# A change to a kernel

A Trainium2 kernel in raw Bass. Each change is traced through the code before it is run; then its result is given, and at the end why.

## The inputs

From the reference program:

~~~python
D_MODEL = 1024
BATCH = 1
SEQ = 256
DEPTH = 2
N_MIXERS = 3
GRID_W = 64
Q_BLOCK = 128
EPS = 1e-6
D_FF = 2816
FFN_RES = 0.5
DIFF_HEAD_DIM = 64
DIFF_HEADS = D_MODEL // (2 * DIFF_HEAD_DIM)
ROPE_THETA = 500000.0
ROPE_DIMS = DIFF_HEAD_DIM // 4
NA_HEAD_DIM = 64
NA_HEADS = D_MODEL // NA_HEAD_DIM
NA_WIN_H = 8
NA_WIN_W = 16
GQA_HEAD_DIM = 64
GQA_Q_HEADS = D_MODEL // GQA_HEAD_DIM
GQA_KV_HEADS = GQA_Q_HEADS // 4
AXIAL_THETA = 10000.0
N_A = len(range(0, DEPTH, N_MIXERS))
N_B = len(range(1, DEPTH, N_MIXERS))
N_C = len(range(2, DEPTH, N_MIXERS))
DEPTH_2 = 1
HEAD_DIM = 64
N_MOBA_HEADS = 8
N_FOX_HEADS = 8
MOBA_WIDTH = N_MOBA_HEADS * HEAD_DIM
FOX_WIDTH = N_FOX_HEADS * HEAD_DIM
MOBA_BLOCK = 256
MOBA_TOPK = 3
Q_CHUNK = 128
ROPE_DIM = HEAD_DIM // 4
D_FF_2 = 11 * D_MODEL // 4
CONV_WIDTH = 3
NORM_EPS = 1e-6
N_BRANCH = 2
NEG_INF = -1e30
IN_SPLITS = (MOBA_WIDTH, MOBA_WIDTH, MOBA_WIDTH, FOX_WIDTH, FOX_WIDTH, FOX_WIDTH, N_FOX_HEADS, N_BRANCH * D_MODEL)
def setup_inputs(seed=0):
    out = dict(first_inputs(seed))
    for name, value in second_inputs(seed + 1).items():
        if name != "x":
            out[name + "_2"] = value
    return out
def setup_inputs(seed=0):
    import zlib
    import numpy as np
    out = dict(_drawn_inputs(seed))
    spreads = {}
    factors = {'attn_norm_g_2': 8.0,
     'b_forget_2': 8.0,
     'b_gate_2': 5.538,
     'moba_q_norm_g_2': 8.0,
     'moba_k_norm_g_2': 8.0,
     'fox_q_norm_g_2': 8.0,
     'fox_k_norm_g_2': 8.0,
     'ffn_norm_g_2': 6.829,
     'ffn_conv_b_2': 8.0}
    for name, (base, spread) in spreads.items():
        noise = np.random.default_rng([zlib.crc32(name.encode()), seed]).standard_normal(out[name].shape)
        drawn = base * np.exp(spread * noise) if base else spread * noise
        out[name] = __import__('jax').numpy.asarray(drawn.astype(out[name].dtype))
    for name, factor in factors.items():
        out[name] = (out[name] * factor).astype(out[name].dtype)
    return out
~~~

## The kernel

This version passes the check below. Parts that the changes do not touch are left out, as marked.

~~~python
from contextlib import ExitStack
import concourse.bass as bass
from concourse import mybir
F32 = mybir.dt.float32
F32R = mybir.dt.float32r
ALU = mybir.AluOpType
ACT = mybir.ActivationFunctionType
AX_X = mybir.AxisListType.X
P = 128
S = 256
NT = S // P
D = 1024
# ... lines 13 to 18 left out
DMA2 = 32
# ... lines 20 to 37 left out
def build(nc, x, norm_g, ffn1_wg, ffn1_wu, ffn1_wd, ffn2_wg, ffn2_wu, ffn2_wd, diff_w_in, diff_w_out,
# ... lines 39 to 43 left out
    with ctx:
# ... lines 45 to 48 left out
        raw = sb("raw", [P, RING, 2, 512])
        whi = sb("whi", [P, RING, 2, 512], F32R)
# ... lines 51 to 126 left out
        ps = ctx.enter_context(nc.psum_tensor("ps", [P, 8, 512], F32))
        Y, Z = 0, 4
        scratch = nc.dram_tensor("rpb_scratch", (64, 508), F32, kind="Internal").ap()
        s_dma = [sem(f"unit_landed{i}") for i in range(RING)]
        s_hi = sem("hi_done")
# ... lines 132 to 226 left out
        def load(sp, n0, it, dsts_srcs):
            s = slot(n0)
            sp.wait_ge(s_lo, n0 + 1 + RING * it)
            for dst, src in dsts_srcs(raw[:, s]):
                sp.dma_start(dst, src).then_inc(s_dma[s], 16)
        def hi(act, n0, it=0):
            if isinstance(it, int) and n0 + RING * it >= N_UNITS:
                return
            s = slot(n0)
            act.wait_ge(s_dma[s], DMA2 * (n0 // RING + 1) + DMA2 * it)
            act.wait_ge(s_used, n0 + 1 + RING * it)
            nc.scalar.copy(whi[:, s], raw[:, s]).then_inc(s_hi, 1)
        def lo(dve, n0, it=0):
            if isinstance(it, int) and n0 + RING * it >= N_UNITS:
                return
            s = slot(n0)
            dve.wait_ge(s_hi, n0 + 1 + RING * it)
            nc.vector.tensor_tensor(wlo[:, s], raw[:, s], whi[:, s].bitcast(F32), ALU.subtract).then_inc(s_lo, 1)
        def mm3(outs, ahi, alo, s, i, start, stop):
            last = None
            for t in range(NT):
                c = slice(t * P, (t + 1) * P)
                nc.tensor.matmul(outs[t], ahi[:, c], whi[:, s, i], start=start, stop=False)
                nc.tensor.matmul(outs[t], ahi[:, c], wlo[:, s, i], start=False, stop=False)
                last = nc.tensor.matmul(outs[t], alo[:, c], whi[:, s, i], start=False, stop=stop)
            return last
        def rounded_first(pe, r, ins, s):
            pe.wait_ge(s_xh, XB[r] + 1)
            for i, (k, outs, start) in enumerate(ins):
                for t in range(NT):
                    c = slice(t * P, (t + 1) * P)
                    nc.tensor.matmul(outs[t], xhi[:, k, c], whi[:, s, i], start=start, stop=False)
                    nc.tensor.matmul(outs[t], xhi[:, k, c], wlo[:, s, i], start=False, stop=False)
            pe.wait_ge(s_xl, XB[r] + 1)
            for i, (k, outs, start) in enumerate(ins):
                for t in range(NT):
                    last = nc.tensor.matmul(outs[t], xlo[:, k, t * P:(t + 1) * P], whi[:, s, i], start=False, stop=False)
            last.then_inc(s_used, 1)
        def rounded_part(pe, n0, r, j, t):
            s, c, o = slot(n0 + j), slice(t * P, (t + 1) * P), ps[:, Y + t]
            pe.wait_ge(s_hi, n0 + j + 1)
            pe.wait_ge(s_xh, XB[r] + 4 * t + j + 1)
            for i in range(2):
                nc.tensor.matmul(o, xhi[:, 2 * j + i, c], whi[:, s, i], start=j == 0 and i == 0, stop=False)
# ... lines 271 to 273 left out
        def rest_part(pe, n0, r, j, t):
            s, c, o = slot(n0 + j), slice(t * P, (t + 1) * P), ps[:, Y + t]
            pe.wait_ge(s_xl, XB[r] + 4 * t + j + 1)
            for i in range(2):
                last = nc.tensor.matmul(o, xlo[:, 2 * j + i, c], whi[:, s, i], start=False, stop=j == UP - 1 and i == 1)
# ... lines 279 to 305 left out
        def first_of_all(pe, n0, mid):
            def rounded(j, t, part):
                s, c, o = slot(n0 + j), slice(t * P, (t + 1) * P), ps[:, Y + t]
                if part is whi:
                    pe.wait_ge(s_hi, n0 + j + 1)
# ... lines 311 to 313 left out
                for i in range(2):
                    nc.tensor.matmul(o, xhi[:, 2 * j + i, c], part[:, s, i], start=part is whi and j == 0 and i == 0, stop=False)
            rounded(0, 0, whi)
            rounded(0, 0, wlo)
            rest_part(pe, n0, 0, 0, 0)
            rounded(1, 0, whi)
# ... lines 320 to 322 left out
            rounded(0, 1, whi)
            rounded(1, 1, whi)
# ... lines 325 to 327 left out
            rounded(2, 0, whi)
# ... lines 329 to 332 left out
            rounded(2, 1, whi)
            rounded(2, 0, wlo)
            rounded(2, 1, wlo)
            rounded(3, 0, whi)
            rounded(3, 1, whi)
# ... lines 338 to 342 left out
        def held_rows(pe, units, base, r):
            for t in range(NT):
                c = slice(t * P, (t + 1) * P)
                for u, (n0, ahi, alo, ready) in enumerate(units):
# ... lines 347 to 353 left out
                    for i in range(2):
                        o = ps[:, base + 2 * t + i]
                        nc.tensor.matmul(o, ahi[:, c], whi[:, s, i], start=False, stop=False)
                        nc.tensor.matmul(o, ahi[:, c], wlo[:, s, i], start=False, stop=False)
                        last = nc.tensor.matmul(o, alo[:, c], whi[:, s, i], start=False, stop=end)
# ... lines 359 to 375 left out
        def last_rows(pe, n0, acts, base, ready=None):
            for u in range(2):
                pe.wait_ge(s_lo, RING + n0 + u + 1)
            for idx, u in ((0, 0), (1, 0), (0, 1), (1, 1), (2, 0), (2, 1), (3, 0), (3, 1)):
# ... lines 380 to 385 left out
                nc.tensor.matmul(o, ahi[:, c], whi[:, w, i], start=False, stop=False)
                nc.tensor.matmul(o, ahi[:, c], wlo[:, w, i], start=False, stop=False)
                last = nc.tensor.matmul(o, alo[:, c], whi[:, w, i], start=False, stop=u == 1)
# ... lines 389 to 397 left out
        def keep_warm(pe, count, out_):
            for _ in range(count):
                nc.tensor.matmul(out_, ident, ident, start=True, stop=True)
# ... lines 401 to 494 left out
        def next_dve(dve, r, gain, last):
# ... lines 496 to 498 left out
            for j in range(2):
                lo(dve, last - 1 + j + RING)
        def post_dve(dve, steps, q, last, r, gain):
            dve.wait_ge(s_gp, 16 * (q + 1))
            for t in range(NT):
# ... lines 504 to 511 left out
                if t == 0:
                    lo(dve, last - 2 + RING)
# ... lines 514 to 542 left out
        def gate_up(pe, n0, it, units=range(UP)):
            for j in units:
                col_unit(pe, n0 + j, it, j, [Z, Z + 1])
        def ffn_pe_with(pe, f, n0, r, turn, early=False, nr=None, mid=None):
# ... lines 547 to 576 left out
            keep_warm(pe, 6, ps[:, Z, 0:P])
# ... lines 578 to 634 left out
        def ffn_dve(dve, f, n0):
# ... lines 636 to 657 left out
            lo(dve, n0 + RING)
            gated(0, Y)
            for j in range(1, UP):
                lo(dve, n0 + RING + j)
            hidden(0, 0)
            hidden(0, 1)
            def body(it):
                for j in range(3):
                    lo(dve, n0 + RING + 4 + j, it)
                gated(it + 1)
                lo(dve, n0 + RING + 7, it)
                if not isinstance(it, int):
                    dve.wait_ge(s_hc, 2 * b + 2 * (it + 1) + 2)
                    turn_blocks(it + 1, range(2))
                    lo(dve, n0 + RING + 8, it)
                    turn_blocks(it + 1, range(2, 4))
                    lo(dve, n0 + RING + 9, it)
# ... lines 675 to 679 left out
                lo(dve, n0 + RING + 8, it)
# ... lines 681 to 710 left out
        def tops_dve(dve, n0, units=range(UP)):
            for j in units:
                lo(dve, n0 + RING + j)
# ... lines 714 to 734 left out
        def part_quarter(pe, n0, r, u, at):
# ... lines 736 to 739 left out
            nc.tensor.matmul(o, xhi[:, k, c], whi[:, s, i], start=k == 0, stop=False)
            nc.tensor.matmul(o, xhi[:, k, c], wlo[:, s, i], start=False, stop=False)
            last = nc.tensor.matmul(o, xlo[:, k, c], whi[:, s, i], start=False, stop=False)
# ... lines 743 to 1215 left out
        def conv_ffn_dve(dve, steps):
# ... lines 1217 to 1240 left out
            for j in range(4):
                lo(dve, n0 + RING + j)
# ... lines 1243 to 1245 left out
            def body(it):
                for j in range(3):
                    lo(dve, n0 + RING + 4 + j, it)
# ... lines 1249 to 1255 left out
                lo(dve, n0 + RING + 7, it)
                if not isinstance(it, int):
                    lo(dve, n0 + RING + 8, it)
                conv(it + 1)
                if not isinstance(it, int):
                    lo(dve, n0 + RING + 9, it)
# ... lines 1262 to 1264 left out
                for j in range(2):
                    hidden(it + 1, j)
                    lo(dve, n0 + RING + 8 + j, it)
# ... lines 1268 to 1318 left out
        def _(pool):
            steps = Steps(pool, s_p)
            pool.dma_start(rowsB[B_ATTN:B_ATTN + 8], attn_norm_g_2.rearrange("a (k c) -> (a k) c", c=P)).then_inc(s_rowsB, 16)
            pool.dma_start(rowsB[B_FFN:B_FFN + 8], ffn_norm_g_2.rearrange("a (k c) -> (a k) c", c=P)).then_inc(s_rowsB, 16)
            pool.dma_start(rowsB[B_SUB:B_SUB + 1], diff_subln).then_inc(s_rowsB, 16)
            pool.dma_start(rowsB[B_CONV:B_CONV + 66], ffn_conv_w_2.rearrange("a j (k c) -> (a j k) c", c=P)).then_inc(s_rowsB, 16)
            pool.dma_start(rowsB[B_CONV + 66:B_CONV + 88], ffn_conv_b_2.rearrange("a (k c) -> (a k) c", c=P)).then_inc(s_rowsB, 16)
            nc.gpsimd.memset(nh[:], -0.5).then_inc(s_nh, 1)
            pool.wait_ge(s_nh, 1)
            pre_pool(pool, steps, 0)
            pool.dma_start(cst[:, P:], const_pack[:, P:C_END]).then_inc(s_cst2, 16)
            nc.gpsimd.memset(pad, MASKED).then_inc(s_pad, 1)
            pool.wait_ge(s_pad, 1)
            for r in range(GR):
                src = bass.AP(na_rpb.tensor, (7 - r) * 31, [[15 * 31, NAH], [31, GR], [1, 31]])
                pool.dma_start(pad[r::GR, :, 48:79], src).then_inc(s_rp, 16)
            pool.wait_ge(s_rp, 16 * GR)
            nc.gpsimd.tensor_copy(padx.rearrange("p (x j) -> p j x", j=4), pad).then_inc(s_ilv, 1)
            pool.wait_ge(s_ilv, 1)
            pool.dma_start(scratch, padx).then_inc(s_scr, 16)
            pool.dma_start(win, const_pack[:, C_WIN:C_ALL].rearrange("p (w k) -> p w k", w=4)).then_inc(s_win, 16)
            pool.wait_ge(s_scr, 16)
            for i in range(64):
                w, cc = i // 16, i % 16
                if i % 8 == 0:
                    pool.wait_ge(s_ht, i // 8 + 1)
                src = bass.AP(scratch.tensor, 4 * (NW[w] // 4 - 16 * w - cc + GW - 1), [[508, 8], [8 * 508, 8], [1, P]])
                pool.dma_start(nab[cc::16, :, w], src).then_inc(s_nab, 16)
            pool.dma_start(lamv[:].rearrange("p a c -> p (a c)"), diff_lambda.rearrange("a b c -> a (b c)").broadcast_to([P, 4 * HD])).then_inc(s_lam, 16)
            for i, g in enumerate((moba_q_norm_g_2, moba_k_norm_g_2, fox_q_norm_g_2, fox_k_norm_g_2)):
                pool.dma_start(qkg[:, i], g.broadcast_to([P, HD])).then_inc(s_b2, 16)
            pool.dma_start(bfg[:], b_forget_2.broadcast_to([P, 8])).then_inc(s_b2, 16)
            pool.dma_start(wf[:], w_in_2[0, :, 3072:3080].rearrange("(k p) c -> p k c", p=P)).then_inc(s_wf, 16)
            post_pool(pool, steps, 0, 0.5)
            pre_pool(pool, steps, 1)
            zero_pool(pool, 0, 1)
            for g in range(4):
                pool.wait_ge(s_ss, g + 1)
                c = slice(4 * (g // 2), 4 * (g // 2) + 4)
                rstd(steps, ro[:, g % 2, c], sso[:, g % 2, c], P).then_inc(s_ro, 1)
            post_pool(pool, steps, 1, 1.0)
            pre_pool(pool, steps, 2)
            pool.wait_ge(s_nab, 16 * 64)
            pool.wait_ge(s_win, 16)
            for i in range(NAP):
                pool.wait_ge(s_used, used(n["f1"] + 3 * i))
                v = nab[:, i // 2, 2 * (i % 2):2 * (i % 2) + 2]
                nc.gpsimd.tensor_tensor(v, v, win[:, 2 * (i % 2):2 * (i % 2) + 2], ALU.add).then_inc(s_nar, 1)
            post_pool(pool, steps, 2, 0.5)
            pre_pool(pool, steps, 3)
            post_pool(pool, steps, 3, 0.5)
            pre_pool(pool, steps, 4)
            pool.wait_ge(s_rx, 5)
            nc.gpsimd.memset(qB[0:HD, :, :, HD:P], 0.0).then_inc(s_kz, 1)
            nc.gpsimd.memset(qB[HD:P, :, :, 0:HD], 0.0).then_inc(s_kz, 1)
            q_move_pool(pool)
            for half in range(2):
                na_values(pool, half, 1)
            post_pool(pool, steps, 4, 1.0)
            pre_pool(pool, steps, 5)
            post_pool(pool, steps, 5, 0.5)
            pool.dma_start(bgate, b_gate_2.rearrange("a b c -> a (b c)").broadcast_to([P, 2 * D])).then_inc(s_aux2, 16)
            pre_pool(pool, steps, 6)
            zero_pool(pool, 2, 6)
            nc.gpsimd.memset(lf4, 0.0).then_inc(s_one, 1)
            pool.wait_ge(s_one, 1)
            nc.gpsimd.memset(cL[HD:P].bitcast(F32), 1.0).then_inc(s_one, 1)
            pool.wait_ge(s_one, 2)
            nc.gpsimd.memset(cB[0:HD], 1.0).then_inc(s_one, 1)
            pool.wait_ge(s_one, 3)
            for t in range(NT):
                pool.wait_ge(s_ss, 4 + 2 * (t + 1))
                rstd(steps, ro[:, t], sso[:, t], HD).then_inc(s_ro, 1)
            pre_pool(pool, steps, 7)
            conv_ffn_pool(pool)
        @block.scalar
        def _(act):
            rows = norm_g.rearrange("i j (k c) -> (i j k) c", c=P)
            act.dma_start(rowsA[0:KT], rows[0:KT]).then_inc(s_rows, 16)
            act.dma_start(rowsA[KT:], rows[KT:]).then_inc(s_rowsA, 16)
# ... lines 1399 to 1407 stand in the diff
            split_act(act, 0, gainA(0, 0), 1, 1)
            hi(act, 3)
            act.wait_ge(s_gT, 2)
            nc.scalar.copy(gA[:, KT:], ps[:, Y + 2, KT:96])
            nc.scalar.copy(gB[:], ps[:, Y + 2, P:P + B_END]).then_inc(s_gev, 1)
            for s in s_x:
                act.wait_ge(s, 16)
            hi(act, 4)
            for t in range(NT):
                pre_act(act, 0, t)
            hi(act, 5)
            ffn_act(act, 0, n["f0"], 0)
            post_act(act, 0, 1, n["f0"] + 65, 0.5, 1, gainA(0, 2), 1)
            def na_qkv_act(n0, r):
                for e in range(4):
                    tops_act(act, n0 + UP * e)
                    evac_act(act, 1, n0, e, r, IN_ORDER)
                tops_act(act, n0 + UP * 4, range(2))
                na_k_act(act)
                tops_act(act, n0 + UP * 4, range(2, UP))
                evac_act(act, 1, n0, 4, r, IN_ORDER)
                hi(act, n0 + UP * 5 + RING)
                def between(i):
                    if i == 8:
                        evac_act(act, 1, n0, 5, r, IN_ORDER)
                    if i in (2, 4, 7):
                        hi(act, n0 + UP * 5 + RING + (2, 4, 7).index(i) + 1)
                    if i in (14, 18):
                        hi(act, n["out1"] + RING + i // 18)
                return between
            def qkv_act(m, n0, r):
                for e in range(5):
                    tops_act(act, n0 + UP * e)
                    evac_act(act, m, n0, e, r, IN_ORDER)
                if m == 0:
                    act.wait_ge(s_scr, 16)
                qT_act(act, m)
                kT_act(act, m)
                tops_act(act, n0 + UP * 5, range(1))
                def between(i):
                    if i == 10:
                        evac_act(act, m, n0, 5, r, IN_ORDER)
                    if i in (2, 6, 10):
                        hi(act, n0 + UP * 5 + RING + 1 + i // 4)
                    if i == 16:
                        act.wait_ge(s_sub, 1)
                        out_act(act, 2, 0, Y, 2, gain_sub)
                return between
            act.wait_ge(s_lsum, 1)
            nc.scalar.activation(lam[:, 2:4], lam[:, 0:2], ACT.Exp).then_inc(s_lexp, 1)
            attn_act(act, 0, "diff", qkv_act(0, n["qkv0"], 1))
            for j in range(2):
                hi(act, n["out0"] + RING + j)
            out_act(act, 2, 1, Z, 1, gain_sub)
            for j in range(2, 5):
                hi(act, n["out0"] + RING + j)
            post_act(act, 1, 2, n["out0"] + 7, 1.0, 3, gainA(0, 4), 2)
            ffn_act(act, 1, n["f1"], 2)
            post_act(act, 2, 3, n["f1"] + 65, 0.5, 4, gainA(1, 0), 3)
            ffn_act(act, 2, n["f2"], 3)
            post_act(act, 3, 4, n["f2"] + 65, 0.5, 5, gainA(1, 2), 4)
            na_act(act, n["qkv1"], na_qkv_act(n["qkv1"], 4))
            for j in range(2, 5):
                hi(act, n["out1"] + RING + j)
            post_act(act, 4, 5, n["out1"] + 7, 1.0, 7, gainA(1, 4), 5)
            ffn_act(act, 3, n["f3"], 5)
            post_act(act, 5, 6, n["f3"] + 65, 0.5, 8, gainB(B_ATTN), 6)
            n0, ng = n["qkv2"], n["gates"]
            act.wait_ge(s_wf, 16)
            nc.scalar.copy(wfx[:, :, 0:8], wf[:]).then_inc(s_wfh, 1)
            for e in range(4):
                tops_act(act, n0 + UP * e)
                evac_act(act, 2, n0, e, 6, B2_ORDER)
            act.wait_ge(s_qa, 16)
            act.wait_ge(s_qv, 16)
            for k in range(4):
                if k == 3:
                    act.wait_ge(s_ss, 5)
                nc.scalar.activation(sq4[k], qkv[:, k // 2, (k % 2) * 1536:(k % 2) * 1536 + D],
                                     ACT.Square).then_inc(s_sq, 1)
            tops_act(act, n0 + UP * 4)
            evac_act(act, 2, n0, 4, 6, B2_ORDER)
            tops_act(act, n0 + UP * 5)
            evac_act(act, 2, n0, 5, 6, B2_ORDER)
            act.wait_ge(s_fv, 2)
            nc.scalar.activation(lf[:, 1], lf[:, 1], ACT.Exp, scale=-1.0).then_inc(s_fe, 1)
            act.wait_ge(s_fe, 1)
            nc.scalar.activation(lf[:, 1], lf[:, 1], ACT.Ln, bias=1.0).then_inc(s_fe, 1)
            tops_act(act, ng)
            act.wait_ge(s_fc, 1)
            nc.scalar.copy(cH, ps[:, Y, 0:S]).then_inc(s_fh, 1)
            tops_act(act, ng + UP)
            qT_act(act, 2)
            tops_act(act, ng + 2 * UP, range(2))
            kT_act(act, 2)
            tops_act(act, ng + 2 * UP, range(2, UP))
            tops_act(act, ng + 3 * UP, range(1))
            nb, no = n["bra"] + RING, n["out2"] + RING
            def between_act(i):
                if i in (2, 3, 5):
                    hi(act, ng + 3 * UP + RING + (i + 1) // 2)
                if i == 14:
                    out_act(act, 9, 0, Y, 2)
                if i == 17:
                    hi(act, nb)
            def sigmoid(g):
                nc.scalar.activation(gates[:, :, g * D:(g + 1) * D], gates[:, :, g * D:(g + 1) * D],
                                     ACT.Sigmoid).then_inc(s_sg, 1)
            attn_act(act, 2, "b2", between_act)
            act.wait_ge(s_g, 8)
            sigmoid(0)
            hi(act, nb + 1)
            out_act(act, 9, 1, Z, 1)
            hi(act, nb + 2)
            hi(act, nb + 3)
            sigmoid(1)
            hi(act, nb + 4)
            hi(act, nb + 5)
            out_act(act, 10, 0, Y, 2)
            hi(act, nb + 6)
            hi(act, nb + 7)
            hi(act, no)
            out_act(act, 10, 1, Z + 2, 1)
            for j in range(1, 6):
                hi(act, no + j)
            split_act(act, 11, gainB(B_FFN), 0, 0)
            next_act(act, 11, gainB(B_FFN), 7, n["out2"] + 7)
            conv_ffn_act(act)
        @block.vector
# ... lines 1537 to 1544 stand in the diff
            split_dve(dve, 0, gainA(0, 0), 1, 0)
            lo(dve, 2)
            split_dve(dve, 0, gainA(0, 0), 1, 1)
            lo(dve, 3)
            for i in range(4, RING):
                lo(dve, i)
            dve.wait_ge(s_gev, 2)
            dve.wait_ge(s_rx, 1)
            ffn_dve(dve, 0, n["f0"])
            post_dve(dve, steps, 0, n["f0"] + 65, 1, gainA(0, 2))
            def na_qkv_dve(n0, r):
                for e in range(4):
                    for j in range(UP):
                        tops_dve(dve, n0 + UP * e, range(j, j + 1))
                        if e == 2:
                            q_turn_dve(dve, j)
                    evac_dve(dve, 1, n0, e, r, IN_ORDER)
                tops_dve(dve, n0 + UP * 4, range(2))
                na_k_dve(dve)
                tops_dve(dve, n0 + UP * 4, range(2, UP))
                evac_dve(dve, 1, n0, 4, r, IN_ORDER)
                lo(dve, n0 + UP * 5 + RING)
                def between(i):
                    if i == 8:
                        evac_dve(dve, 1, n0, 5, r, IN_ORDER)
                    if i in (3, 5, 8):
                        lo(dve, n0 + UP * 5 + RING + (3, 5, 8).index(i) + 1)
                    if i in (15, 17):
                        lo(dve, n["out1"] + RING + i // 17)
                return between
            def qkv_dve(m, n0, r, rotate):
                for e in range(4):
                    tops_dve(dve, n0 + UP * e)
                    evac_dve(dve, m, n0, e, r, IN_ORDER)
                if rotate:
                    dve.wait_ge(s_qa, 6 * m + 4)
                    dve.wait_ge(s_qv, 6 * m + 4)
                    dve.wait_ge(s_scr, 16)
                    rope_dve(dve, steps, 0, 32)
                tops_dve(dve, n0 + UP * 4)
                evac_dve(dve, m, n0, 4, r, IN_ORDER)
                kT_dve(dve, m)
                tops_dve(dve, n0 + UP * 5, range(1))
                def between(i):
                    if i == 10:
                        evac_dve(dve, m, n0, 5, r, IN_ORDER)
                    if i in (3, 7, 11):
                        lo(dve, n0 + UP * 5 + RING + (i + 1) // 4)
                    if i == 17:
                        out_dve(dve, 2, 0, Y, 2, gain_sub)
                return between
            dve.wait_ge(s_lam, 16)
            steps.done(nc.vector.tensor_tensor(lamp[:], lamv[:].rearrange("p (a b) c -> p a b c", b=2)[:, :, 0],
                                               lamv[:].rearrange("p (a b) c -> p a b c", b=2)[:, :, 1], ALU.mult))
            nc.vector.tensor_reduce(lam[:, 0:2], lamp[:], AX_X, ALU.add).then_inc(s_lsum, 1)
            dve.wait_ge(s_lexp, 1)
            steps.done(nc.vector.tensor_tensor(lam[:, 5:6], lam[:, 3:4], lam[:, 2:3], ALU.subtract))
            steps.done(nc.vector.tensor_scalar(lam[:, 4:5], lam[:, 5:6], -LAM_INIT, None, ALU.add))
            dve.wait_ge(s_gev, 2)
            nc.vector.tensor_scalar(gB[:, B_SUB:B_SUB + 1], gB[:, B_SUB:B_SUB + 1], 1.0 - LAM_INIT, None,
                                    ALU.mult).then_inc(s_sub, 1)
            dve.wait_ge(s_cst2, 16)
            attn_dve(dve, steps, 0, "diff", qkv_dve(0, n["qkv0"], 1, True))
            lo(dve, n["out0"] + RING)
            out_dve(dve, 2, 1, Z, 1, gain_sub)
            for j in range(1, 5):
                lo(dve, n["out0"] + RING + j)
            post_dve(dve, steps, 1, n["out0"] + 7, 3, gainA(0, 4))
            dve.wait_ge(s_rx, 3)
            ffn_dve(dve, 1, n["f1"])
            post_dve(dve, steps, 2, n["f1"] + 65, 4, gainA(1, 0))
            dve.wait_ge(s_rx, 4)
            ffn_dve(dve, 2, n["f2"])
            post_dve(dve, steps, 3, n["f2"] + 65, 5, gainA(1, 2))
            between = na_qkv_dve(n["qkv1"], 4)
            dve.wait_ge(s_nar, NAP)
            na_dve(dve, steps, between)
            for j in range(2, 5):
                lo(dve, n["out1"] + RING + j)
            post_dve(dve, steps, 4, n["out1"] + 7, 7, gainA(1, 4))
# ... lines 1625 to 1666 left out
            nc.vector.tensor_scalar(lf[:, 2], lf[:, 0], 0.0, None, ALU.min).then_inc(s_fv, 1)
            dve.wait_ge(s_fv, 1)
            nc.vector.scalar_tensor_tensor(out=lf[:, 1], in0=lf[:, 2], scalar=-2.0, in1=lf[:, 0],
                                           op0=ALU.mult, op1=ALU.add).then_inc(s_fv, 1)
            head_scale(1)
            dve.wait_ge(s_fe, 2)
            dve.wait_ge(s_one, 3)
            nc.vector.tensor_tensor(lf4.rearrange("p t (g c) -> p t g c", g=4)[:, :, :, 0:8],
                                    lf[:, 2].unsqueeze(2).broadcast_to([P, NT, 4, 8]),
                                    lf[:, 1].unsqueeze(2).broadcast_to([P, NT, 4, 8]), ALU.subtract).then_inc(s_fv, 1)
            tops_dve(dve, ng)
            dve.wait_ge(s_aux2, 16)
            gate_logits(0)
            rope_dve(dve, steps, 0, 16)
            dve.wait_ge(s_fh, 1)
            steps.done(nc.vector.tensor_copy(cL[0:32], cH[0:32].bitcast(F32)))
            steps.done(nc.vector.tensor_tensor(cL[32:64], ps[32:64, Y, 0:S], cH[32:64].bitcast(F32), ALU.subtract))
            steps.done(nc.vector.tensor_scalar(cB[64:96], cH[64:96].bitcast(F32), -1.0, None, ALU.mult))
            nc.vector.tensor_tensor(cB[96:128], cH[96:128].bitcast(F32), ps[96:128, Y, 0:S], ALU.subtract).then_inc(s_fcv, 1)
            tops_dve(dve, ng + UP)
            gate_logits(1)
            tops_dve(dve, ng + 2 * UP, range(2))
            kT_dve(dve, 2)
            tops_dve(dve, ng + 2 * UP, range(2, 3))
            gate_logits(2)
            tops_dve(dve, ng + 2 * UP, range(3, UP))
            nb = n["bra"] + RING
            def between_dve(i):
                if i in (1, 3, 4, 9):
                    lo(dve, ng + 3 * UP + RING + (1, 3, 4, 9).index(i))
                if i == 5:
                    gate_logits(3)
                if i == 15:
                    out_dve(dve, 9, 0, Y, 2)
            def merged(half):
                for t in range(NT):
                    idx, c = 2 * half + t, slice(half * 512, (half + 1) * 512)
                    dve.wait_ge(s_used, used(n["brb"] + 2 * half + 1))
                    if idx >= 2:
                        dve.wait_ge(s_src, SB[10] + idx - 1)
                    steps.done(nc.vector.tensor_tensor(sqa[:, t * 512:(t + 1) * 512], gates[:, t, D + c.start:D + c.stop],
                                                       ps[:, (Z if half else Z + 2) + t], ALU.mult))
                    nc.vector.tensor_tensor(osb[:, t, c], osb[:, t, c], sqa[:, t * 512:(t + 1) * 512], ALU.add).then_inc(s_src, 1)
            attn_dve(dve, steps, 2, "b2", between_dve)
            lo(dve, nb)
            out_dve(dve, 9, 1, Z, 1)
            lo(dve, nb + 1)
            dve.wait_ge(s_used, used(n["bra"] + 3))
            dve.wait_ge(s_sg, 1)
            for t in range(NT):
                steps.done(nc.vector.tensor_tensor(osb[:, t], gates[:, t, 0:D], bank(Y + 2 * t), ALU.mult))
            lo(dve, nb + 2)
            lo(dve, nb + 3)
            dve.wait_ge(s_sg, 2)
            merged(0)
            lo(dve, nb + 4)
            out_dve(dve, 10, 0, Y, 2)
            lo(dve, nb + 5)
            merged(1)
            lo(dve, nb + 6)
            out_dve(dve, 10, 1, Z + 2, 1)
            lo(dve, nb + 7)
            for j in range(5):
                lo(dve, n["out2"] + RING + j)
            def first_tile():
                lo(dve, n["out2"] + RING + 5)
                split_dve(dve, 11, gainB(B_FFN), 0, 0)
            add_dve(dve, 7, n["out2"] + 7, first_tile)
            next_dve(dve, 11, gainB(B_FFN), n["out2"] + 7)
            conv_ffn_dve(dve, steps)
        @block.tensor
        def _(pe):
            pe.sem_inc(s_used, RING)
            pe.wait_ge(s_cst, 16)
            keep_warm(pe, 5, ps[:, Y + 3, 0:P])
            pe.wait_ge(s_rows, 16)
            nc.tensor.transpose(ps[:, Y + 2, 0:KT], rowsA[0:KT], ident[0:KT, 0:KT]).then_inc(s_gT, 1)
            def turn_rows():
                pe.wait_ge(s_rowsB, 80)
                pe.wait_ge(s_rowsA, 16)
# ... lines 1747 to 1754 stand in the diff
                for e in range(1, 5):
                    chunk_pe(pe, m, n0, e, range(UP))
                pe.wait_ge(s_qr, 1)
                pe.wait_ge(s_cst2, 16)
                pe.wait_ge(s_qa, 6 * m + 4)
                pe.wait_ge(s_qv, 6 * m + 4)
                qk_turn(pe, m, kind, 0)
                chunk_pe(pe, m, n0, 5, range(1))
                qk_turn(pe, m, kind, 1)
                no = n0 + 24
                def between(i):
                    if i == 1:
                        chunk_pe(pe, m, n0, 5, range(1, 2))
                    if i in (3, 5, 7, 9):
                        last_chunk_half(pe, n0 + UP * 5 + (i + 1) // 4 + 1, (i + 1) // 4 + 1, (i - 3) // 2 % 2, Z + 2, Z + 3)
                    if i == 15:
                        turn_out(pe, 2, o_sb, 0, Y, 2)
                    if i == 18:
                        part_unit(pe, no, 2, 0, 0, (Y, Y + 2))
                return between
            def na_qkv_pe(n0, r):
                first_chunk(pe, n0, r)
                for e in (1, 2):
                    chunk_pe(pe, 1, n0, e, range(UP))
                chunk_pe(pe, 1, n0, 3, range(UP))
                chunk_pe(pe, 1, n0, 4, range(2))
                pe.wait_ge(s_qa, 6 + 4)
                pe.wait_ge(s_qv, 6 + 4)
                qk_turn(pe, 1, "na", 1)
                chunk_pe(pe, 1, n0, 4, range(2, UP))
                pe.wait_ge(s_qtd, 1)
                pe.wait_ge(s_kta, 4 + 3)
                pe.wait_ge(s_ktv, 4 + 3)
                chunk_pe(pe, 1, n0, 5, range(1))
                def between(i):
                    if i in (0, 1, 2, 3, 5, 6):
                        at = i + 2 - i // 5
                        last_chunk_half(pe, n0 + UP * 5 + at // 2, at // 2, at % 2, Y, Y + 2)
                    if i == 10:
                        pe.wait_ge(s_qa, 12)
                        pe.wait_ge(s_qv, 12)
                    if 10 <= i < 18:
                        part_quarter(pe, n0 + 24, 6, (i - 10) // 4, (i - 10) % 4)
                return between
            def last_chunk_half(pe, n0, j, i, b0, b1):
                s = slot(n0)
                pe.wait_ge(s_lo, RING + n0 + 1)
                last = mm3([ps[:, b0], ps[:, b1]], xhi[:, 2 * j + i], xlo[:, 2 * j + i], s, i, False, j == UP - 1 and i == 1)
                if i == 1:
                    last.then_inc(s_used, 1)
            attn_pe(pe, 0, "diff", qkv_pe(0, n["qkv0"], 1, "diff"))
            part_unit(pe, n["out0"], 2, 1, 0, (Y, Y + 2))
            part_unit(pe, n["out0"], 2, 2, 0, (Y + 1, Y + 3))
            turn_out(pe, 2, o_sb, 1, Z, 1)
            part_unit(pe, n["out0"], 2, 3, 0, (Y + 1, Y + 3))
            end_rows(pe, n["out0"], 2, 3)
            ffn_pe(pe, 1, n["f1"], 3, 4)
            ffn_pe(pe, 2, n["f2"], 4, 5)
            na_pe(pe, na_qkv_pe(n["qkv1"], 5))
            part_unit(pe, n["out1"], 6, 2, 0, (Y + 1, Y + 3))
            part_unit(pe, n["out1"], 6, 3, 0, (Y + 1, Y + 3))
            end_rows(pe, n["out1"], 6, 7)
            ffn_pe(pe, 3, n["f3"], 7, 8)
            n0, ng = n["qkv2"], n["gates"]
            def gate_pe(c, units):
                if c < 2:
                    pe.wait_ge(s_qa, 17 + c)
                    pe.wait_ge(s_qv, 17 + c)
                else:
                    pe.wait_ge(s_g, 2 * (c - 1))
                for j in units:
                    col_unit(pe, ng + UP * c + j, 0, j, [Z + 2 * (c % 2), Z + 2 * (c % 2) + 1])
            def forget_logits(t):
                c = slice(t * P, (t + 1) * P)
                o = ps[:, Y, t * 16:t * 16 + 16]
                for k in range(KT):
                    nc.tensor.matmul(o, xhi[:, k, c], wfx[:, k], start=k == 0, stop=False)
                    ins = nc.tensor.matmul(o, xlo[:, k, c], wfx[:, k], start=False, stop=k == KT - 1)
                ins.then_inc(s_fz, 1)
            first_chunk(pe, n0, 8)
# ... lines 1835 to 1927 left out
~~~

## The check

Each version is built for the chip and then run in the instruction-level simulator with its race detector on. The run must end, and the outputs must be finite and agree with the reference within bounds. A version can fail by a data race, a semaphore race, a deadlock, NaN or inf, wrong values, a read of memory that it has not written, or a refusal by the build. The simulator fills memory that was never written with NaN and refuses most reads of bytes that still belong to an earlier tile.

## Change 1, to the kernel above

~~~diff
--- before.py
+++ after.py
@@ -1399,9 +1399,9 @@
             act.wait_ge(s_gT, 1)
             nc.scalar.copy(gA[:, 0:KT], ps[:, Y + 2, 0:KT]).then_inc(s_gev, 1)
             act.wait_ge(s_gev, 1)
-            hi(act, 0)
             split_act(act, 0, gainA(0, 0), 0, 0)
             split_act(act, 0, gainA(0, 0), 0, 1)
+            act.wait_ge(s_hi, 1)
             hi(act, 1)
             split_act(act, 0, gainA(0, 0), 1, 0)
             hi(act, 2)
@@ -1537,8 +1537,10 @@
         def _(dve):
             steps = Steps(dve, s_v)
             dve.sem_inc(s_lo, RING)
+            dve.wait_ge(s_dma[0], DMA2)
+            nc.vector.tensor_copy(whi[:, 0], raw[:, 0]).then_inc(s_hi, 1)
+            lo(dve, 0)
             dve.wait_ge(s_gev, 1)
-            lo(dve, 0)
             split_dve(dve, 0, gainA(0, 0), 0, 0)
             lo(dve, 1)
             split_dve(dve, 0, gainA(0, 0), 0, 1)
@@ -1747,8 +1749,8 @@
                 nc.tensor.transpose(ps[:, Y + 2, 0:96], rowsA, ident[0:96, 0:96])
                 nc.tensor.transpose(ps[:, Y + 2, P:P + B_END], rowsB, ident[0:B_END, 0:B_END]).then_inc(s_gT, 1)
             turn_half(pe, 0, 0, 0)
+            keep_warm(pe, 2, ps[:, Y + 3, 0:P])
             turn_half(pe, 0, 0, 1)
-            keep_warm(pe, 2, ps[:, Y + 3, 0:P])
             ffn_pe(pe, 0, n["f0"], 0, 1, turn_rows)
             def qkv_pe(m, n0, r, kind):
                 first_chunk(pe, n0, r)
~~~

### Trace

1. The hunks, in order.
   - ACT: `hi(act, 0)` goes. `act.wait_ge(s_hi, 1)` enters after two `split_act` calls, before `hi(act, 1)`.
   - DVE: after `dve.sem_inc(s_lo, RING)` come a wait on `s_dma[0]`, a `tensor_copy` from `raw[:, 0]` to `whi[:, 0]` that increments `s_hi`, and `lo(dve, 0)`. The wait on `s_gev` now follows them.
   - PE: `keep_warm(pe, 2, ps[:, Y + 3, 0:P])` moves between `turn_half(pe, 0, 0, 0)` and `turn_half(pe, 0, 0, 1)`. It touches bank 3, columns 0 to 127.

2. The removed call carried two waits. In `hi` with n0 = 0 and it = 0 they are `s_dma[0]` >= 32*(0+1) = 32 and `s_used` >= 1. The new DVE code keeps the 32 (`DMA2 = 32`). Is the lost `s_used` wait needed? PE meets it with `pe.sem_inc(s_used, RING)`, before any matmul, so it protects no earlier reader of slot 0. Unit 0 is the first printed use of that slot, so its loss exposes nothing there.

3. Does the copy read landed bytes? `load` issues its transfers with `then_inc(s_dma[s], 16)`, and two of them make 32. The Trainium skill's DMA page warns that an intermediate value, or transfers sharing a semaphore with a later one, can mislead. Here the full count of both transfers is awaited. The next load into slot 0 needs `s_lo` >= RING + 1, which only `lo(dve, 0)` supplies after this wait. No increment of the next unit can help meet 32.

4. Does DVE read its own result too early? `lo(dve, 0)` first executes `dve.wait_ge(s_hi, 1)`, and the copy carries that increment. The VectorE page says that the DRAIN alone does not make such a read safe, whereas a semaphore does. The subtract reads `raw[:, 0]` and `whi[:, 0].bitcast(F32)` after the wait. Closed.

5. `s_hi` now has two incrementing engines. Can ACT supply the first count? ACT's order is the two splits, `act.wait_ge(s_hi, 1)`, then `hi(act, 1)`. Hence 0 to 1 is DVE, and 1 to 2 is ACT, ordered after it. Unit 2 gives 3 and unit 3 gives 4. `pe.wait_ge(s_hi, n0 + j + 1)` for unit 0 asks 1, so it means slot 0. A middle unit k still asks k + 1, and the total stays the same. The bodies of the splits are left out, but their printed calls name no ring unit. The added wait closes the count question for the printed increments.

6. Is slot 0 safe on reuse? Unit RING is rounded by ACT after `s_dma[0]` >= 64 and `s_used` >= RING + 1. The latter requires PE to finish unit 0, whose high part was awaited through `s_hi`. The new raw load also waits for `lo(dve, 0)`, which follows the copy. Both the whi rewrite and raw rewrite are ordered.

7. Can the earlier DVE wait form a cycle? DVE gives `s_lo` RING before blocking, enough for `load` of unit 0, which waits for 1. The DMA then needs neither `s_gev` nor a split. ACT produces the first `s_gev` after `s_gT`, and needs `s_hi` only later. DVE reaches `s_hi` = 1 without ACT. PE has already primed `s_used`. The printed waits contain no cycle. The order of issue on SP is left out, but the old DVE path also needed unit 0 to land before its first split.

8. Is the new copy legal, and does it round? It takes F32 in SBUF to F32R in SBUF, with matching slot shape [P, 2, 512]. The code elsewhere writes F32R `cL` from an F32 view by `nc.vector.tensor_copy`. The low part is computed against the bytes actually stored in `whi`, so a different rounding is compensated. The Trainium skill does not say how VectorE rounds to float32r; that leaves a small numeric doubt confined to unit 0. Its 2-port mode may delay GpSimd, which is timing only.

9. Do the moved warm matmuls destroy a turned tile or collide? `turn_half` is left out. Previously bank 3 was overwritten after both halves, with no wait between, so neither half could be held in columns 0 to 127 there awaiting a reader. Now half 0 remains before the warm pair, and half 1 follows in PE order. Printed ACT gain reads use bank 2. The start flags clear bits only in bank 3; no printed accumulation is open there. A later PE write follows in queue order, and its completion covers the earlier matmuls, as the TensorE page states that MATMULs complete in program order. The unseen half body prevents a full bank list, but no printed line gives a conflict.

10. The remaining DVE shift is only `s_gev`: it still precedes `split_dve(..., 0, 0)`, the first printed gain consumer, while `lo(dve, 0)` reads no gain. Nothing found is a fault. The riskiest access is the DVE write of `whi[:, 0]` feeding both `lo` and PE, closed by `s_hi` together with ACT's wait for 1 before its own increment. The forecast is a pass, with float32r rounding and the unseen `turn_half` as residual doubts.

Verdict before the run: it passes the check (chance of passing: 90 in 100).

### Result

The version passed the check. It also gave the right result on a Trainium2 chip.

## Why change 1 passed

A near version failed with a semaphore race:

~~~text
SemaphoreRace: Activation (I-1450) increments semaphore 106:hi_done from 1 to 2 and is not ordered after DVE (I-3144)'s wait for it >= 1, which can be met by DVE (I-3142) (incremented it to 1) and also by this update: on hardware the wait may pass after either.
~~~

From that version to this one:

~~~diff
--- before.py
+++ after.py
@@ -1402,4 +1402,5 @@
             split_act(act, 0, gainA(0, 0), 0, 0)
             split_act(act, 0, gainA(0, 0), 0, 1)
+            act.wait_ge(s_hi, 1)
             hi(act, 1)
             split_act(act, 0, gainA(0, 0), 1, 0)
~~~

Two engines now increment `s_hi`: DVE with the new `tensor_copy` into `whi[:, 0]`, and ACT from `hi(act, 1)` on. DVE's `lo(dve, 0)` waits for `s_hi` >= 1, so the count must mean that slot 0 is written. ACT's `act.wait_ge(s_hi, 1)` keeps that true. ACT cannot make its first increment until the count is already 1, and the DVE copy alone can bring it there.

The near version lacks only that line. Its message says that Activation's increment from 1 to 2 is not ordered after DVE's wait for >= 1, which DVE (I-3142) or this update could meet. I-3142 is likely the copy, I-3144 the subtract in `lo(dve, 0)`, and I-1450 the copy in `hi(act, 1)`. Had ACT come first, `lo(dve, 0)` could have subtracted an unwritten `whi[:, 0]`. That outcome on a chip was not run.

The rule comes from the message: an increment that another engine's wait does not count, but that could meet it, must be ordered so that it cannot be the one that does. In the kernel before the change, every printed increment of `s_hi` came from ACT in unit order. The DVE self-wait is also needed: the VectorE page says DRAIN does not make a same-engine read safe, and a semaphore does.

The trace in hindsight. The forecast was right. Step 5 decided it: it orders 0 to 1 by DVE and 1 to 2 by ACT, through `act.wait_ge(s_hi, 1)`; step 4 adds the DVE self-wait. The recount agrees: 32 for the first landing, 64 for the second, RING + 1 for `s_used` and `s_lo` on reuse of slot 0. Step 5 leaned on unseen split bodies and step 9 on the unseen `turn_half`, both marked as such. Step 8 left the rounding of float32r on DVE open; the right result in the simulator and on the chip settles that it is good enough here, though not how it rounds. The chip result also leaves no visible harm from the moved `keep_warm`.

To carry over. When the first increment of a counting semaphore moves to another engine, check that the old engine's own next increment is ordered after that first one, or after the waits that it meets, so that each value still names one unit.
